# A change to a kernel

A Trainium2 kernel in Tile. Each change is traced through the code before it is run; then its result is given, and at the end why.

## The inputs

From the reference program:

~~~python
D_MODEL = 2048
BATCH = 1
SEQ = 256
DEPTH = 2
CHUNK = 64
N_A_LAYERS = DEPTH // 2
N_B_LAYERS = DEPTH - N_A_LAYERS
RWKV_HEAD = 64
RWKV_HEADS = D_MODEL // RWKV_HEAD
DECAY_LORA = 96
AAA_LORA = 96
MV_LORA = 64
GATE_LORA = 256
N_MIX = 6
LNX_EPS = 1e-5 * RWKV_HEAD
FOX_HEAD = 128
FOX_HEADS = D_MODEL // FOX_HEAD
Q_BLOCK = 128
D_FF = 4 * D_MODEL
RMS_EPS = 1e-6
kernel_name = "rwkv7_fox_yoco_hybrid"
_drawn_inputs = setup_inputs
def setup_inputs(seed: int = 0) -> dict:
    key = jax.random.key(seed)
    ks = iter(jax.random.split(key, 40))
    D = D_MODEL
    nrm = lambda shape, scale: jax.random.normal(next(ks), shape, jnp.float32) * scale
    unif = lambda shape, lo, hi: jax.random.uniform(next(ks), shape, jnp.float32, lo, hi)
    na, nb = N_A_LAYERS, N_B_LAYERS
    return {
        "x": nrm((BATCH, SEQ, D), 1.0),
        "mix_norm": 1.0 + nrm((DEPTH, D), 0.02),
        "ffn_norm": 1.0 + nrm((DEPTH, D), 0.02),
        "final_norm": 1.0 + nrm((D,), 0.02),
        "rwkv_x_mix": unif((na, N_MIX, D), 0.0, 1.0),
        "rwkv_w_rkv": nrm((na, 3, D, D), D ** -0.5),
        "rwkv_w0": unif((na, D), -6.0, -1.0),
        "rwkv_w1": nrm((na, D, DECAY_LORA), D ** -0.5),
        "rwkv_w2": nrm((na, DECAY_LORA, D), 0.5 * DECAY_LORA ** -0.5),
        "rwkv_a0": nrm((na, D), 0.1),
        "rwkv_a1": nrm((na, D, AAA_LORA), D ** -0.5),
        "rwkv_a2": nrm((na, AAA_LORA, D), AAA_LORA ** -0.5),
        "rwkv_v0": nrm((na - 1, D), 0.1),
        "rwkv_v1": nrm((na - 1, D, MV_LORA), D ** -0.5),
        "rwkv_v2": nrm((na - 1, MV_LORA, D), MV_LORA ** -0.5),
        "rwkv_g1": nrm((na, D, GATE_LORA), D ** -0.5),
        "rwkv_g2": nrm((na, GATE_LORA, D), GATE_LORA ** -0.5),
        "rwkv_k_k": 0.85 + nrm((na, D), 0.02),
        "rwkv_k_a": 1.0 + nrm((na, D), 0.02),
        "rwkv_r_k": nrm((na, RWKV_HEADS, RWKV_HEAD), 0.1),
        "rwkv_lnx_w": 1.0 + nrm((na, D), 0.02),
        "rwkv_lnx_b": nrm((na, D), 0.02),
        "rwkv_w_o": nrm((na, D, D), D ** -0.5),
        "kv_norm": 1.0 + nrm((D,), 0.02),
        "w_kvf": nrm((D, 2 * D + FOX_HEADS), D ** -0.5),
        "b_f": nrm((FOX_HEADS,), 0.1),
        "fox_w_q": nrm((nb, D, D), D ** -0.5),
        "fox_w_o": nrm((nb, D, D), D ** -0.5),
        "mlp_w_up": nrm((DEPTH, D, D_FF), D ** -0.5),
        "mlp_w_down": nrm((DEPTH, D_FF, D), D_FF ** -0.5),
    }
def setup_inputs(seed=0):
    import zlib
    import numpy as np
    out = dict(_drawn_inputs(seed))
    spreads = {}
    factors = {'final_norm': 25.468,
     'rwkv_w1': 4.344,
     'rwkv_w2': 4.286,
     'rwkv_k_k': 17.761,
     'rwkv_k_a': 4.313,
     'rwkv_lnx_w': 5.174,
     'rwkv_lnx_b': 4.873,
     'kv_norm': 16.942,
     'b_f': 2.721,
     'ffn_norm': 2.735}
    for name, (base, spread) in spreads.items():
        noise = np.random.default_rng([zlib.crc32(name.encode()), seed]).standard_normal(out[name].shape)
        drawn = base * np.exp(spread * noise) if base else spread * noise
        out[name] = __import__('jax').numpy.asarray(drawn.astype(out[name].dtype))
    for name, factor in factors.items():
        out[name] = (out[name] * factor).astype(out[name].dtype)
    return out
~~~

## The kernel

This version passes the check below. Parts that the changes do not touch are left out, as marked.

~~~python
import math
from collections import deque
from contextlib import ExitStack
import numpy as np
import concourse.bass as bass
import concourse.tile as tile
from concourse import mybir
from concourse._compat import with_exitstack
F32 = mybir.dt.float32
F32R = mybir.dt.float32r
F16 = mybir.dt.float16
AF = mybir.ActivationFunctionType
ALU = mybir.AluOpType
PSUM = bass.MemoryType.PSUM
DRAM = bass.MemoryType.DRAM
P = 128
T = 256
D = 2048
KT = D // P
FF = 4 * D
CH = 64
NCH = T // CH
NPAIR = D // P
HEADS = 16
LN_EPS = 1e-5 * 64
RMS_EPS = 1e-6
CDEC = math.exp(-0.5)
NEG = -1.0e30
WK, WSP = 2, 4
WARM = 16
VEC = ["mix0", "mix1", "ffn0", "ffn1", "fin", "kvn", "xm0", "xm1", "xm2", "xm3", "xm4", "xm5",
       "w0", "a0", "kk", "ka", "rk", "lnw", "lnb"]
VIX = {n: i for i, n in enumerate(VEC)}
C32 = {"ident": 128, "mle": 64, "mlt": 64, "nmlt": 64, "onesbd": 128, "scan": 256, "causal": 128}
C16 = {"ib0t": 64, "ids": 64, "ib0": 64, "ib1": 64, "ib2": 64, "ib3": 64, "ib4": 64, "ib5": 64}
def _offsets(d):
    o, r = 0, {}
    for k, n in d.items():
        r[k] = (o, n)
        o += n
    return r, o
C32_OFF, C32_N = _offsets(C32)
C16_OFF, C16_N = _offsets(C16)
def shape_constants():
# ... lines 45 to 53 left out
    c["scan"] = np.tile((np.arange(T) % CH != 0)[None, :], (P, 1))
# ... lines 55 to 68 left out
ENG = {
# ... lines 70 to 73 left out
MIX = {
# ... lines 75 to 77 left out
STREAMS_A = (["first", "ln", "h", "la", "lw", "mk"] + [n for u in range(8) for n in (f"gk{u}", f"prep{u}")] + ["lg", "gate"]
             + ["mr"] + [f"gr{u}" for u in range(8)] + ["mv"] + [f"gv{g}" for g in G4] + [f"inv{u}" for u in range(8)])
STREAMS_B = [f"rec{u}" for u in range(8)] + ["wo2", "wo3", "wo0", "wo1", "xl0", "xl1"] + [f"wt{g}" for g in G4]
ORDER_A = STREAMS_A
ORDER_B = STREAMS_B
class Tape:
    def __init__(self):
        self.ops = None
    def record(self, gen):
        self.ops, self.step = [], 0
        for _ in gen:
            self.step += 1
        ops, self.ops = self.ops, None
        return ops
class Tap:
    def __init__(self, tape, eng, letter):
        self._t, self._e, self._l = tape, eng, letter
    def __getattr__(self, name):
        f = getattr(self._e, name)
        def call(*a, **k):
            if self._t.ops is None:
                return f(*a, **k)
            self._t.ops.append((self._l, self._t.step, f, a, k))
        return call
def emit(stream, op):
    return op[2](*op[3], **op[4])
@with_exitstack
def trunk_kernel(ctx: ExitStack, tc: tile.TileContext, xin, vecs, bfv, c32, c16, w_rkv, w1, w2, a1, a2, g1, g2,
# ... lines 106 to 109 left out
    PE, S, V, G, Q = (Tap(tape, e, n) for e, n in ((nc.tensor, "P"), (nc.scalar, "S"), (nc.vector, "V"),
                                                   (nc.gpsimd, "G"), (nc.sync, "Q")))
    mm = PE.matmul
    act = S.activation
    dma = ldma = sdma = Q.dma_start
    cpool = ctx.enter_context(tc.tile_pool(name="const", bufs=1))
    wraw = ctx.enter_context(tc.tile_pool(name="wraw", bufs=4))
    wsp = ctx.enter_context(tc.tile_pool(name="wsp", bufs=5))
    big = ctx.enter_context(tc.tile_pool(name="big", bufs=1))
    psm = ctx.enter_context(tc.tile_pool(name="psm", bufs=4, space=PSUM))
    pss = ctx.enter_context(tc.tile_pool(name="pss", bufs=4, space=PSUM))
    dpool = ctx.enter_context(tc.tile_pool(name="scratch", bufs=1, space=DRAM))
    opA = big.tile([P, KT, 2, T], F32R, name="opA")
    opB = big.tile([P, KT, 2, T], F32R, name="opB")
    opAH, opAL, opBH, opBL = opA[:, :, 0, :], opA[:, :, 1, :], opB[:, :, 0, :], opB[:, :, 1, :]
    xT = big.tile([P, KT, T], F32, name="xT")
    xsrc = xin.rearrange("(k p) t -> p k t", p=P)
    XG = ((0, 4), (4, 8), (8, 12), (12, 14), (14, 16))
    for k0, k1 in XG:
        dma(xT[:, k0:k1, :], xsrc[:, k0:k1, :])
    vec = cpool.tile([P, len(VEC) * KT], F32, name="vec")
    dma(vec, vecs)
    k32 = cpool.tile([P, C32_N], F32, name="k32")
    dma(k32, c32)
    k16 = cpool.tile([P, C16_N], F16, name="k16")
    dma(k16, c16)
    bf = cpool.tile([HEADS, 1], F32, name="bf")
    dma(bf, bfv)
    ones = cpool.tile([P, P], F32, name="ones")
    G.memset(ones, 1.0)
    eps_r = cpool.tile([P, 1], F32, name="eps_r")
    G.memset(eps_r, RMS_EPS)
    eps_l = cpool.tile([P, 1], F32, name="eps_l")
    G.memset(eps_l, LN_EPS)
    negv = cpool.tile([P, 2 * KT], F32, name="negv")
    def C(n):
        o, m = (C32_OFF[n] if n in C32_OFF else C16_OFF[n])
        return (k32 if n in C32_OFF else k16)[:, o:o + m]
    def vcol(n, k):
        i = VIX[n] * KT + k
        return vec[:, i:i + 1]
    def cp(n, o, i):
        if ENG[n] == "S":
            S.copy(o, i)
        else:
            (V if ENG[n] == "V" else G).tensor_copy(o, i)
    def tt(n, o, a, b, op):
        (V if ENG[n] == "V" else G).tensor_tensor(o, a, b, op=op)
    def side(name):
        return pss.tile([P, 512], F32, tag="side", name=name)
    def bcast(ap, n):
        return ap[:, None, :].to_broadcast([ap.shape[0], n, ap.shape[1]])
    def load_split(src, p, nk, n, per=1, wraw=wraw, wsp=wsp):
        raw = wraw.tile([p, nk, n], F32, tag="wr", name="wr")
        if callable(src):
            src(raw)
        else:
            dma(raw, src)
        hl = []
        for k in range(0, nk, per):
            h = wsp.tile([p, per, n], F32R, tag="wh", name="wh")
            S.copy(h, raw[:, k:k + per, :])
            lo = wsp.tile([p, per, n], F32R, tag="wl", name="wl")
            V.tensor_tensor(lo, raw[:, k:k + per, :], h.bitcast(F32), op=ALU.subtract)
            hl += [(h[:, i, :], lo[:, i, :]) for i in range(per)]
        return hl
    def mm3(ps, wh, wl, xh, xl, first, last, bank_first=True):
        mm(ps, wh, xh, start=first and bank_first, stop=False, skip_group_check=True)
        mm(ps, wh, xl, start=False, stop=False, skip_group_check=True)
        mm(ps, wl, xh, start=False, stop=last, skip_group_check=True)
    def by_pair(w, k0, col):
        def load(raw):
            for q in range(2):
                dma(raw[q * CH:(q + 1) * CH], w[(k0 + q) * P:(k0 + q + 1) * P, col:col + 512]
                    .rearrange("(h v) n -> v h n", h=2))
        return load
    def gemm_steps(w, col, xh, xl, evac, ks=None, ps=None, ready=None, pairs=False):
        ks = list(range(KT)) if ks is None else list(ks)
        if ps is None:
            ps = []
        fresh = not ps
        if fresh:
            ps += [psm.tile([P, 2, T], F32, tag="mm", name="mm") for _ in range(2)]
        for k0 in ks[::2]:
            hl = load_split(by_pair(w, k0, col) if pairs else
                            w[k0 * P:(k0 + 2) * P, col:col + 512].rearrange("(k p) n -> p k n", p=P), P, 2, 512)
            for kk in range(2):
                k = k0 + kk
                assert ready is None or ready(k)
                h, lo = hl[kk]
                for m in range(4):
                    mm3(ps[m // 2][:, m % 2, :], h[:, m * P:(m + 1) * P], lo[:, m * P:(m + 1) * P],
                        xh[:, k, :], xl[:, k, :], k == ks[0] and fresh, k == KT - 1, m % 2 == 0)
                yield
        if evac is not None:
            for b in range(2):
                evac(b, ps[b])
    wide = {"n": 1}
    def wide_sums(w, col, x, wpools, per=2):
        wide["n"] += 1
        ps = [(psm if wide["n"] % 2 else pss).tile([P, 512], F32, tag="mm" if wide["n"] % 2 else "side", name="mmw")
              for _ in range(4)]
        for k0 in range(0, KT, WK):
# ... lines 213 to 225 left out
    def halves_sum(t, ps):
        for j in range(2):
            S.copy(t[:, j, :], ps[j][:, T:2 * T])
            V.tensor_tensor(t[:, j, :], ps[j][:, 0:T], t[:, j, :], op=ALU.add)
    def narrow_steps(w, col, x, evac, ks=None, ps=None, ready=None):
        ks = list(range(KT)) if ks is None else list(ks)
        ps = [] if ps is None else ps
        if not ps:
            ps += [psm.tile([P, 512], F32, tag="mm", name="mmn") for _ in range(2)]
        for k0 in ks[::4]:
# ... lines 236 to 248 left out
    def gemm_wide(w, col, x, name, pool, wpools, evac):
        ps = wide_sums(w, col, x, wpools)
        for b in range(2):
            t = pool.tile([P, 2, T], F32, tag=name, name=name, bufs=3)
            for j in range(2):
                S.copy(t[:, j, :], ps[2 * b + j][:, T:2 * T])
                V.tensor_tensor(t[:, j, :], ps[2 * b + j][:, 0:T], t[:, j, :], op=ALU.add)
            evac(b, t)
    def gemm_group(*args, **kw):
        for _ in gemm_steps(*args, **kw):
            pass
    all_ops = {}
    def record(names):
        for n in names:
            all_ops[n] = tape.record(streams[n])
            continue
            last = None
            for op in []:
                if op[0] != "P" or op[:2] != last:
                    rec.setdefault(n + op[0], deque()).append([])
                rec[n + op[0]][-1].append(op)
                last = op[:2]
    last = {}
    def replay(order):
        for n in order:
            for op in all_ops[n]:
                last[op[0]] = emit(n, op)
    def merge(*parts):
        live = [[g, n, 0] for g, n in parts]
        while live:
            s = min(live, key=lambda e: e[2] / e[1])
            try:
                next(s[0])
                s[2] += 1
            except StopIteration:
                live.remove(s)
    def chain(*gens):
        for g in gens:
            yield from g
    class Norm:
        def __init__(self, pool, name):
            self.pool, self.name = pool, name
            self.acc = pool.tile([P, 2, T], F32, tag="nacc", name="nacc")
            self.first, self.tail = True, []
        def add(self, kp, last=False):
            xs = xT[:, 2 * kp:2 * kp + 2, :]
            if last:
                self.tail.append(self.pool.tile([P, 2, T], F32, tag="nsq", name="nsq"))
# ... lines 297 to 303 left out
            else:
                sq = self.pool.tile([P, 2, T], F32, tag="nsq", name="nsq")
                act(sq, xs, AF.Square)
                G.tensor_tensor(self.acc, self.acc, sq, op=ALU.add)
        def ln(self):
            ps = side("nps")[:, 0:T]
            parts = [self.acc[:, 0, :], self.acc[:, 1, :]]
            parts += [t[:, j, :] for t in self.tail for j in range(2)]
            for j, t in enumerate(parts):
                mm(ps, ones, t, start=j == 0, stop=j == len(parts) - 1)
            self.l = self.pool.tile([P, T], F32, tag="nln", name="nln")
            act(self.l, ps, AF.Ln, bias=eps_r, scale=1.0 / D)
        def power(self, e, tag, scale=None):
            r = self.pool.tile([P, T], F32, tag=tag, name=tag)
            act(r, self.l, AF.Exp, scale=e)
            if scale is not None:
                V.tensor_scalar(r, r, scale, None, op0=ALU.mult)
            return r
    def operand(gain, kp, oh, ol):
        for k in (2 * kp, 2 * kp + 1):
            act(oh[:, k, :], xT[:, k, :], AF.Copy, scale=vcol(gain, k))
            V.scalar_tensor_tensor(ol[:, k, :], xT[:, k, :], vcol(gain, k), oh[:, k, :].bitcast(F32),
                                   op0=ALU.mult, op1=ALU.subtract)
    def split(src, oh, ol, gp=False):
        S.copy(oh, src)
        (G if gp else V).tensor_tensor(ol, src, oh.bitcast(F32), op=ALU.subtract)
    def mlp(layer, norm, pool, wpools, a, b, final):
        wide["n"] = 1
        y = pool.tile([P, 2, D], F32, tag="y", name="y", bufs=1)
        late = []
        def down_group(c, g):
            pool_, tag = ((pss, "side"), (psm, "mm"))[g // 2]
            ps = [pool_.tile([P, 512], F32, tag=tag, name="mmd") for _ in range(2)]
# ... lines 337 to 356 left out
        def finish(g):
            for j in range(2):
                kp = 2 * g + j
                tp = side("ytp").rearrange("p (k t) -> p k t", k=2)
                for kk in range(2):
                    for i in range(2):
                        n = (2 * kp + kk) * P
                        PE.transpose(tp[:, kk, i * P:(i + 1) * P], y[:, i, n:n + P], C("ident"))
                xs = xT[:, 2 * kp:2 * kp + 2, :]
                V.tensor_tensor(xs, tp, xs, op=ALU.add)
                final(kp)
        for c in range(FF // D):
            for g in range(4):
                def up_evac(i, t, g=g):
                    act(t, t, AF.Relu)
                    s = pool.tile([P, 2, T], F32, tag="ms", name="ms", bufs=3)
                    G.tensor_tensor(s, t, t, op=ALU.mult)
                    k = 4 * g + 2 * i
                    split(s, b[:, k:k + 2, 0, :], b[:, k:k + 2, 1, :])
# ... lines 376 to 379 left out
                if c == 0 and g == 3:
# ... lines 381 to 383 left out
                    rc = pool.tile([P, 2], F32, tag="rc", name="rc", bufs=1)
# ... lines 385 to 390 left out
    HA, HB = H = slice(0, 64), slice(64, 128)
    OWN, SWAP = 0, 1
    U = NPAIR // 2
    def scratch(name, w=2 * T):
        return dpool.tile([U, P, w], F32, name=name)
    s_r, s_g, s_k2, s_e3, s_at, s_b, s_k, s_y, s_zk, s_p = (
        scratch(f"s_{n}") for n in ("r", "g", "k2", "e3", "at", "b", "k", "y", "zk", "p"))
    s_v = scratch("v")
    WC = cpool.tile([P, NPAIR, NCH], F32, name="WC")
    def fl(t):
        return t.rearrange("p a b -> p (a b)") if len(t.shape) == 3 else t.rearrange("p a b c -> p (a b c)")
    def c3(t):
        return t.rearrange("p (c t) -> p c t", c=NCH)
    def c8(t):
        if len(t.shape) == 3:
            return t.rearrange("p q (c t) -> p (q c) t", c=NCH)
        return t.rearrange("p q c t -> p (q c) t")
    evpool = ctx.enter_context(tc.tile_pool(name="evac", bufs=2))
    def evac_copy(t, b, ps):
        cp(f"ev{b}", t, ps)
    def spill_evac(dst, g):
        def ev(b, ps):
            t = evpool.tile([P, 2, T], F32, tag="ev", name="ev")
            evac_copy(t, b, ps)
            sdma(dst[2 * g + b], fl(t))
        return ev
    ipctx, ppctx = ExitStack(), ExitStack()
    ip = ipctx.enter_context(tc.tile_pool(name="inv", bufs=1, reuse_waits="tile"))
    pp = ppctx.enter_context(tc.tile_pool(name="proj", bufs=1, reuse_waits="tile"))
    hT = pp.tile([P, KT, T + 1], F32, name="hT")
    dT = xT
    lnp = cpool.tile([P, 2, KT], F32, name="lnp")
    onesr = cpool.tile([P, P], F32R, name="onesr")
    def ln_steps():
        V.tensor_copy(onesr, C("onesbd"))
        V.tensor_scalar(negv[:, 0:KT], vec[:, VIX["w0"] * KT:VIX["w0"] * KT + KT], -1.0, None, op0=ALU.mult)
        V.tensor_scalar(negv[:, KT:2 * KT], vec[:, VIX["a0"] * KT:VIX["a0"] * KT + KT], -1.0, None, op0=ALU.mult)
        assert VIX["lnb"] == VIX["lnw"] + 1
        cols = vec[:, VIX["lnw"] * KT:(VIX["lnb"] + 1) * KT].rearrange("p (w u q) -> p q w u", w=2, q=2)
        for h in range(2):
            ps = side(f"lnp{h}")[:, 0:KT].rearrange("p (w u) -> p w u", w=2)
            for q in range(2):
                mm(ps[H[q]], C("ident")[H[h], H[h]], cols[H[h], q], start=True, stop=True, skip_group_check=True)
            V.tensor_copy(lnp.rearrange("p w (u h) -> p h w u", h=2)[:, h], ps)
        yield
    gh = pp.tile([P, 2, T], F32, name="gh")
    rs = gh[:, 0, :]
    def first_steps():
        G.memset(hT[:, :, 0:1], 0.0)
        warm = side("warm")
        for i in range(12):
            mm(warm[:, 0:P], ones, ones, start=True, stop=True)
        ps = side("hps")[:, 0:T]
        n = 0
        for i, (k0, k1) in enumerate(XG):
# ... lines 446 to 456 left out
        for i in range(WARM):
            mm(warm[:, 0:P], ones, ones, start=True, stop=True)
        act(rs, ps, AF.Ln, bias=eps_r, scale=1.0 / D)
        act(rs, rs, AF.Exp, scale=-0.5)
    mixed = {"h": 0, 0: 0, 1: 0, 2: 0}
    def on(n):
        return lambda k: k % MIX[n][0] < MIX[n][1]
    def h_d(k):
        V.scalar_tensor_tensor(hT[:, k, 1:], xT[:, k, :], vcol("mix0", k), rs, op0=ALU.mult, op1=ALU.mult)
        (V if k < 2 else G).tensor_tensor(dT[:, k, :], hT[:, k, 0:T], hT[:, k, 1:], op=ALU.subtract)
    def h_steps():
        for k in range(KT):
            h_d(k)
            mixed["h"] = k + 1
            yield
    def mix(n, k, fast):
        assert k < mixed["h"]
        xs = pp.tile([P, T], F32, tag="xs", name="xs", bufs=3)
        if fast:
            V.scalar_tensor_tensor(xs, dT[:, k, :], vcol(f"xm{n}", k), hT[:, k, 1:], op0=ALU.mult, op1=ALU.add)
        else:
            act(xs, dT[:, k, :], AF.Copy, scale=vcol(f"xm{n}", k))
            G.tensor_tensor(xs, xs, hT[:, k, 1:], op=ALU.add)
        return xs
    def mix_steps(n, oh, ol, fast):
        for k in range(KT):
            split(mix(n, k, fast(k)), oh[:, k, :], ol[:, k, :], ENG["mixl"] == "G")
            mixed[n] = k + 1
            yield
    def lora_in(n, w, rank, nk, fast, done):
        nm = (rank + P - 1) // P
        ps = side("lps").rearrange("p (m t) -> p m t", m=2)
        for k0 in range(0, KT, nk):
            raw = wraw.tile([P, nk, rank], F32, tag="wr", name="wr")
# ... lines 491 to 500 left out
    def sigmoid_tail(o, e):
        act(e, e, AF.Ln, bias=ones[0:e.shape[0], 0:1])
        act(o, e, AF.Exp, scale=-1.0)
    th = pp.tile([96, T], F32, name="th")
    ah = pp.tile([96, T], F32, name="ah")
    def w_done(ps):
        act(th, ps[0:96, 0, :], AF.Exp, scale=-2.0)
        sigmoid_tail(th, th)
        V.tensor_scalar(th, th, 2.0, -1.0, op0=ALU.mult, op1=ALU.add)
    def a_done(ps):
        S.copy(ah, ps[0:96, 0, :])
    def g_done(ps):
        act(gh, ps, AF.Exp, scale=-1.0)
        sigmoid_tail(gh, gh)
    def gate_steps():
        for g in range(4):
            raw = wraw.tile([P, 2, 512], F32, tag="wr", name="wr")
            dma(raw, g2[:, 512 * g:512 * g + 512].rearrange("(k p) n -> p k n", p=P))
            ev = spill_evac(s_g, g)
            for b in range(2):
                ps = psm.tile([P, 2, T], F32, tag="mm", name="mmg")
# ... lines 522 to 528 left out
    def head_sum(name, pool, x):
        h = pool.tile([P, 2 * T], F32R, tag="hsh", name="hsh", bufs=1)
        lo = pool.tile([P, 2 * T], F32R, tag="hsl", name="hsl", bufs=1)
        cp(name + "h", h, fl(x))
        tt(name + "l", lo, fl(x), h.bitcast(F32), ALU.subtract)
        ps = side(name)
        mm(ps, onesr, h, start=True, stop=False)
        mm(ps, onesr, lo, start=False, stop=True)
        return ps
    kraw = {}
    def k_evac(u):
        def ev(ps):
            kraw[u] = pp.tile([P, 2, T], F32, tag="kr", name="kr", bufs=4)
            halves_sum(kraw[u], ps)
        return ev
    def r_evac(u):
        def ev(ps):
            t = evpool.tile([P, 2, T], F32, tag="ev", name="ev")
            halves_sum(t, ps)
            sdma(s_r[u], fl(t))
        return ev
    wa = {}
    finished = set()
    def prep_steps(u):
        p0 = 2 * u
        if u % 2 == 0:
            g = u // 2
            for n, w in (("w", w2), ("a", a2)):
                wa[n] = pp.tile([96, 512], F32, tag=f"{n}2", name=f"{n}2", bufs=1)
                dma(wa[n], w[:, 512 * g:512 * g + 512])
        def tmp(tag, bufs=1):
            return pp.tile([P, 2, T], F32, tag=tag, name=tag, bufs=bufs)
# ... lines 561 to 569 left out
        for w, x, bias, dst in ((wa["w"], th, 0, cs), (wa["a"], ah, KT, a)):
# ... lines 571 to 580 left out
        act(sq, sq, AF.Exp, scale=-0.5)
# ... lines 582 to 585 left out
        e1 = pp.tile([P, 2 * NCH, CH], F32, tag="ke", name="ke")
        act(e1, c8(cs), AF.Exp, scale=-CDEC)
# ... lines 588 to 590 left out
        act(e2, cs, AF.Exp, scale=CDEC)
        k2 = tmp("kk2")
        for q in range(2):
            V.tensor_scalar(k2[:, q, :], a[:, q, :], -1.0, vcol("ka", p0 + q), op0=ALU.add, op1=ALU.mult)
        V.scalar_tensor_tensor(k2, k2, 1.0, kr, op0=ALU.add, op1=ALU.mult)
        sdma(s_k2[u], fl(k2))
        yield
        at = sq
# ... lines 599 to 608 left out
    PREP = 6
    def inv_steps(u):
        def t16(tag, bufs=2):
            return ip.tile([P, 8, CH], F16, tag=tag, name=tag, bufs=bufs)
        def prods(*jobs):
            ps = [side(j[0]).rearrange("p (c t) -> p c t", t=CH) for j in jobs]
            for c in range(8):
                for f in range(len(jobs[0][1])):
                    for j, (_, factors, si, so) in enumerate(jobs):
                        lhs, rhs = factors[f]
                        for h in range(2):
                            a, o = H[h ^ si], H[h ^ so]
                            mm(ps[j][o, c, :], lhs[a, c, :], rhs[a, c, :] if len(rhs.shape) == 3 else rhs[a],
                               start=f == 0, stop=f == len(factors) - 1, skip_group_check=True)
            return ps
        AT = ip.tile([P, 8, CH], F32, tag="AT", name="AT")
        Bi, Ki = (ip.tile([P, 8, CH], F32, tag=n, name=n) for n in ("Bi", "Ki"))
        ldma(AT.rearrange("p c t -> p (c t)"), s_at[u])
        for t, src in ((Bi, s_b), (Ki, s_k)):
# ... lines 628 to 636 left out
        cn = ip.tile([P, 8, CH], F32, tag="cn", name="cn", bufs=2)
        V.tensor_tensor(cn, gb, bcast(C("nmlt"), 8), op=ALU.mult)
        yield
        zk = ip.tile([P, 8, CH], F32, tag="zk", name="zk")
# ... lines 641 to 647 left out
        ps, = prods(("i0", ((chh, C("ids")),), OWN, OWN))
# ... lines 649 to 652 left out
        for s in range(1, 6):
# ... lines 654 to 659 left out
            X, Y = t16("X"), t16("Y")
# ... lines 661 to 663 left out
        ps, = prods(("i4", ((chh, X), (cl, X)), OWN, OWN))
# ... lines 665 to 667 left out
        ps, = prods(("i5", ((t1, Y),), OWN, OWN))
        Yf = ip.tile([P, 8, CH], F32, tag="cn", name="Yf", bufs=2)
        V.tensor_tensor(Yf, Y, ps, op=ALU.add)
        sdma(s_y[u], Yf.rearrange("p c t -> p (c t)"))
        yield
    INV = 17
    def gk(g):
        return narrow_steps(w_rkv[1], 256 * g, opB, k_evac(g), ready=lambda k: k < mixed[1])
    def gr(g):
        return narrow_steps(w_rkv[0], 256 * g, opA, r_evac(g), ready=lambda k: k < mixed[0])
    def gv(g):
        ps = [psm.tile([P, 512], F32, tag="mm", name="mmv") for _ in range(2)]
        for k0 in range(0, KT, 2):
# ... lines 681 to 691 left out
        for i in range(2):
            t = evpool.tile([P, 2, T], F32, tag="ev", name="ev")
# ... lines 694 to 700 left out
    streams, rec = {"first": first_steps(), "ln": ln_steps(), "h": h_steps(), "mk": mix_steps(1, opBH, opBL, on("k")), "mr": mix_steps(0, opAH, opAL, on("r")),
                    "mv": mix_steps(2, opBH, opBL, on("v")), "lw": lora_in(3, w1, 96, 8, on("w"), w_done),
                    "la": lora_in(4, a1, 96, 8, on("a"), a_done), "lg": lora_in(5, g1, 256, 4, on("g"), g_done),
                    "gate": gate_steps()}, {}
# ... lines 705 to 713 left out
    rp = rpctx.enter_context(tc.tile_pool(name="rec", bufs=2, reuse_waits="tile"))
    def rec_steps(u):
        p0 = 2 * u
        half = xT[:, 8 * (u % 2):8 * (u % 2) + 8, :].rearrange("p k t -> p (k t)")
        seg = half.rearrange("p (s n) -> p s n", s=4)
        R8, dg = seg[:, 0:2].rearrange("p h (c t) -> p h c t", t=CH), seg[:, 2].rearrange("p (c t) -> p c t", t=CH)
        Yf = seg[:, 3].rearrange("p (q c n) -> p q c n", q=2, c=NCH)
        RA = rp.tile([P, 2, 2, NCH, CH], F32, tag="RA", name="RA", bufs=2)
        L2 = rp.tile([P, 2, NCH, 2, 2 * CH], F32, tag="L2", name="L2", bufs=2)
        Tt = rp.tile([P, 2, NCH, 2, CH], F32, tag="Tt", name="Tt", bufs=2)
        def ld(tag, s, bufs=1):
            t = rp.tile([P, 2, T], F32, tag=tag, name=tag, bufs=bufs)
            ldma(fl(t), s[u])
            return t
        b8, k8 = c8(ld("b", s_b)), c8(ld("k", s_k))
        r, e3, k2 = ld("r", s_r), ld("e3", s_e3), ld("k2", s_k2)
        for h in range(2):
            own, other = H[h], H[1 - h]
            ldma(RA[own, h].rearrange("p q c n -> p (q c n)"), s_at[u, own])
            ldma(RA[other, h].rearrange("p q c n -> p (q c n)"), s_zk[u, other])
            ldma(Tt[other, h].rearrange("p c q n -> p (c q n)"), s_v[u, other])
        ldma(seg[:, 3], s_y[u])
        Vt = rp.tile([P, NCH, P], F32, tag="Vt", name="Vt", bufs=1)
        for h in range(2):
            ldma(Vt[H[h]].rearrange("p c n -> p (c n)"), s_v[u, H[1 - h]])
        gt = rp.tile([P, 2, T], F32, tag="gt", name="gt", bufs=1)
        for q in range(2):
            ldma(gt[H[q]], s_g[u].rearrange("(h v) (q t) -> q v h t", h=2, q=2)[q])
        for h in range(2):
            G.memset(Tt[H[h], h, 0], 0.0)
            if u < 2:
                G.memset(R8[H[1 - h], h], 0.0)
        yield
        for h in range(2):
            tt("ra", R8[H[h], h], c8(r)[H[h]], c8(e3)[H[h]], ALU.mult)
        tt("dg", dg, bcast(C("ids"), 8), WC[:, p0:p0 + 2, :].rearrange("p q c -> p (q c)")[:, :, None]
           .to_broadcast([P, 8, CH]), ALU.mult)
        yield
        for q in range(2):
            banks = [side(f"g2{h}").rearrange("p (x c t) -> p x c t", x=2, c=NCH) for h in range(2)]
            for c in range(NCH):
                n = slice((NCH * q + c) * CH, (NCH * q + c + 1) * CH)
                for x, src in ((0, b8), (1, k8)):
                    for h in range(2):
                        mm(banks[h][H[h ^ x], :, c, :], src[H[h], NCH * q + c, :], seg[H[h], h:3:2 - h, n], start=True, stop=True,
                           skip_group_check=True)
            for h in range(2):
                d, m = slice(h * CH, (h + 1) * CH), slice((1 - h) * CH, (2 - h) * CH)
                V.tensor_tensor(L2[:, q, :, h, m], banks[h][:, 0], bcast(C("mle"), NCH), op=ALU.mult)
                cp("bt", L2[:, q, :, h, d], banks[h][:, 1])
            yield
        tt("rk", fl(k2), fl(k2), fl(r), ALU.mult)
        bp = [side(f"bs{h}")[:, 0:T] for h in range(2)]
        for q in range(2):
            for h in range(2):
                mm(bp[h][H[q]], vcol("rk", p0 + q)[H[h]].to_broadcast([CH, CH]), k2[H[h], q, :], start=True,
                   stop=True, skip_group_check=True)
        vb = rp.tile([P, 2, T], F32, tag="vb", name="vb", bufs=2)
        for h in range(2):
            S.copy(vb[:, h, :], bp[h])
        yield
        def turned(name, src):
            ps = side(name).rearrange("p (h c t) -> p h c t", h=2, c=NCH)
            for c in range(NCH):
                PE.transpose(ps[:, :, c, :], src(c), C("ident"))
            return ps.rearrange("p h c t -> p h (c t)")
        V.tensor_tensor(vb, turned("vT", lambda c: Vt[:, c, :]), vb, op=ALU.mult)
        yield
        yt = rp.tile([P, NCH, 2, CH], F32, tag="yt", name="yt", bufs=1)
        for c in range(NCH):
            zt = rp.tile([P, 2, CH], F32, tag="zt", name="zt", bufs=2)
            bank = side("zyus").rearrange("p (x q n) -> p x q n", x=4, q=2)
            zp, up = bank[:, 0], bank[:, 1]
            for q in range(2):
                for h in range(2):
                    mm(bank[H[1 - h], 2 + h, q, :], R8[:, h, 4 * q + c, :], Tt[:, h, c, q, :], start=q == 0, stop=True,
                       skip_group_check=True)
            for q in range(2):
                for h in range(2):
                    mm(zp[H[h], q, :], RA[:, h, q, c, :], Tt[:, h, c, q, :], start=False, stop=True,
                       skip_group_check=True)
            if c < NCH - 1:
                sw = rp.tile([P, 2, 2, CH], F32, tag="sw", name="sw", bufs=1)
                tt("sw", sw, Tt[:, :, c], WC[:, p0:p0 + 2, c][:, None, :, None].to_broadcast([P, 2, 2, CH]), ALU.mult)
            cp("zt", zt, zp)
            yield
            for q in range(2):
                for h in range(2):
                    mm(up[H[h], q, :], Yf[H[h], q, c, :], zt[H[h], q, :], start=False, stop=True,
                       skip_group_check=True)
            cp("ua", Tt[HA, 0, c], up[HA])
            cp("ub", Tt[HB, 1, c], up[HB])
            yield
            for q in range(2):
                for h in range(2):
                    for o in (1 - h, h)[:1 + (c < NCH - 1)]:
                        mm(bank[H[o], 2 + h, q, :], L2[:, q, c, h, o * CH:(o + 1) * CH], Tt[:, h, c, q, :], start=False,
                           stop=True, skip_group_check=True)
            for h in range(2):
                if c < NCH - 1:
                    V.tensor_tensor(Tt[H[h], h, c + 1], bank[H[h], 2 + h], sw[H[h], h], op=ALU.add)
            for h in range(2):
                S.copy(yt[H[1 - h], c], bank[H[1 - h], 2 + h])
            yield
        y3 = yt.rearrange("p c q v -> p (c q) v")
        st = rp.tile([P, 8], F32, tag="st", name="st")
        V.tensor_reduce(st, y3, axis=mybir.AxisListType.X, op=ALU.add)
        V.tensor_scalar(st, st, 1.0 / 64, None, op0=ALU.mult)
        tt("ctr", y3, y3, st[:, :, None].to_broadcast([P, 8, CH]), ALU.subtract)
        sq = rp.tile([P, 8, CH], F32, tag="ysq", name="ysq", bufs=1)
        act(sq, y3, AF.Square)
        var = rp.tile([P, 8], F32, tag="var", name="var")
        V.tensor_reduce(var, sq, axis=mybir.AxisListType.X, op=ALU.add)
        yield
        act(var, var, AF.Ln, bias=eps_l, scale=1.0 / 64)
        act(var, var, AF.Exp, scale=-0.5)
        tt("yn", y3, y3, var[:, :, None].to_broadcast([P, 8, CH]), ALU.mult)
        yield
        yp = turned("yT", lambda c: yt[:, c].rearrange("p q v -> p (q v)"))
        y = rp.tile([P, 2, T], F32, tag="ysq", name="y", bufs=1)
        for h in range(2):
            act(y[:, h, :], yp[:, 1 - h, :], AF.Identity, scale=lnp[:, 0, p0 + h:p0 + h + 1],
                bias=lnp[:, 1, p0 + h:p0 + h + 1])
        V.tensor_tensor(fl(y), fl(y), fl(vb), op=ALU.add)
        yield
        tt("ygt", fl(y), fl(y), fl(gt), ALU.mult)
        split(y, opAH[:, p0:p0 + 2, :], opAL[:, p0:p0 + 2, :])
        yield
    def x_steps(i):
        for k in range(8 * i, 8 * i + 8, 4):
            ldma(xT[:, k:k + 4, :], xsrc[:, k:k + 4, :])
        yield
    def wt_steps(g):
        if g >= 2:
            for b in range(2):
                kp = 2 * g + b
                part = evpool.tile([P, 2, T], F32, tag="ev", name="part")
                ldma(fl(part), s_p[kp])
                xs = xT[:, 2 * kp:2 * kp + 2, :]
                G.tensor_tensor(xs, xs, part, op=ALU.add)
            yield
        def ev(b, ps):
            kp = 2 * g + b
            xs = xT[:, 2 * kp:2 * kp + 2, :]
            V.tensor_tensor(xs, ps, xs, op=ALU.add)
            operand("ffn0", kp, opBH, opBL)
        yield from gemm_steps(w_o, 512 * g, opAH, opAL, ev, range(12, 16), po[g] if g < 2 else None, pairs=True)
    po = [[], []]
    for u in range(U):
        streams[f"rec{u}"] = rec_steps(u)
    for i in range(2):
        streams[f"wo{i}"] = gemm_steps(w_o, 512 * i, opAH, opAL, None, range(0, 12), po[i], pairs=True)
        streams[f"wo{2 + i}"] = gemm_steps(w_o, 1024 + 512 * i, opAH, opAL, spill_evac(s_p, 2 + i), range(0, 12), pairs=True)
        streams[f"xl{i}"] = x_steps(i)
    for g in G4:
        streams[f"wt{g}"] = wt_steps(g)
    record(STREAMS_B)
    replay(ORDER_B)
    assert not any(rec.values())
    rpctx.close()
    ipctx.close()
    npool = ctx.enter_context(tc.tile_pool(name="norm", bufs=2, reuse_waits="tile"))
    norm = Norm(npool, "n0")
    norm2 = Norm(npool, "n1")
    def after0(kp):
        norm2.add(kp)
        operand("kvn", kp, opBH, opBL)
    with ExitStack() as behind, tc.tile_pool(name="msp0", bufs=WSP, reuse_waits="tile") as ms, \
            tc.tile_pool(name="mlp0", bufs=2, reuse_waits="tile") as mp:
# ... lines 883 to 887 left out
    s_c = dpool.tile([HEADS, T], F32, name="s_c")
    norm3 = Norm(npool, "n2")
    with tc.tile_pool(name="fox", bufs=2, reuse_waits="tile") as fp:
        kT = fp.tile([P, HEADS, T], F32, name="kT", bufs=1)
        vS = fp.tile([P, 2, HEADS, P], F32, name="vS", bufs=1)
        cT = fp.tile([P, 2, HEADS], F32, name="cT", bufs=1)
        def scaled(g):
            for m in (4 * g, 4 * g + 2):
                V.tensor_tensor(kT[:, m:m + 2, :], kT[:, m:m + 2, :], bcast(rkv, 2), op=ALU.mult)
        wide["n"] = 0
        for g in range(4):
# ... lines 899 to 903 left out
            if g == 2:
                norm2.ln()
                rkv = norm2.power(-0.5, "nr1")
                raw = wraw.tile([P, KT, HEADS], F32, tag="wr", name="wr")
                dma(raw, w_kvf[:, 2 * D:2 * D + HEADS].rearrange("(k p) n -> p k n", p=P))
                wg = fp.tile([P, KT, 2, HEADS], F32R, name="wg", bufs=1)
# ... lines 910 to 915 left out
                zs = fp.tile([2 * HEADS, 2 * T], F32, name="zs", bufs=1)
# ... lines 917 to 920 left out
        sel = fp.tile([2 * HEADS, HEADS], F32, name="sel", bufs=1)
        V.tensor_tensor(sel, C("ident")[0:2 * HEADS, 0:HEADS], C("ident")[0:2 * HEADS, HEADS:2 * HEADS], op=ALU.add)
# ... lines 923 to 925 left out
        z = fp.tile([HEADS, T], F32, name="z", bufs=1)
        za = fp.tile([HEADS, T], F32, name="za", bufs=1)
        V.tensor_tensor(z, zp, rkv[0:HEADS, :], op=ALU.mult)
        V.tensor_scalar(z, z, bf, None, op0=ALU.add)
        V.tensor_scalar(za, z, -1.0, None, op0=ALU.mult)
        V.tensor_tensor(za, z, za, op=ALU.max)
        act(za, za, AF.Exp, scale=-1.0)
        act(za, za, AF.Ln, bias=ones[0:HEADS, 0:1])
        V.scalar_tensor_tensor(z, z, 0.0, za, op0=ALU.min, op1=ALU.subtract)
        V.memset(za, 1.0)
        cum = fp.tile([HEADS, T], F32, name="cum", bufs=1)
        V.tensor_tensor_scan(cum, za, z, 0.0, op0=ALU.mult, op1=ALU.add)
# ... lines 938 to 943 left out
        rT = fp.tile([P, 2], F32, name="rT", bufs=1)
# ... lines 945 to 948 left out
        for g in range(4):
            ps = [psm.tile([P, 512], F32, tag="mm", name="mmv") for _ in range(2)]
# ... lines 951 to 966 left out
        def head_steps(h):
            qT = qs[h // 2][:, h % 2, :]
            csb = fp.tile([P, 3 * P], F32, tag="csb", name="csb", bufs=3)
# ... lines 970 to 976 left out
            lg = fp.tile([P, 3 * P], F32, tag="lg", name="lg", bufs=2)
            st = fp.tile([P, 8], F32, tag="fst", name="fst", bufs=4)
# ... lines 979 to 995 left out
            pt = fp.tile([P, 3 * P], F32, tag="pt", name="pt", bufs=2)
# ... lines 997 to 1001 left out
            o = fp.tile([P, T], F32, tag="o", name="o", bufs=2)
# ... lines 1003 to 1006 left out
        def q_group(g):
            def q_ev(ps):
                qT = fp.tile([P, 2, T], F32, tag="qT", name="qT", bufs=5)
                for j in range(2):
                    S.copy(qT[:, j, :], ps[j][:, T:2 * T])
                    V.tensor_tensor(qT[:, j, :], ps[j][:, 0:T], qT[:, j, :], op=ALU.add)
                V.tensor_tensor(qT, qT, bcast(rq, 2), op=ALU.mult)
                qs[g] = qT
            return narrow_steps(fox_q, 256 * g, opA, q_ev)
        def heads(g):
            live = [head_steps(4 * g + j) for j in range(4)]
            for t in range(4 + 2 * 3):
                for j in range(4):
                    if 0 <= t - 2 * j < 4:
                        next(live[j])
                yield
        po = [[], []]
# ... lines 1024 to 1029 left out
            def fo_evac(ps, kp=g):
                for j in range(2):
                    for i in range(2):
                        xs = xT[:, 2 * kp + j, :]
                        V.tensor_tensor(xs, ps[j][:, i * T:(i + 1) * T], xs, op=ALU.add)
                norm3.add(kp)
                operand("ffn1", kp, opAH, opAL)
# ... lines 1037 to 1041 left out
    with tc.tile_pool(name="msp1", bufs=WSP, reuse_waits="tile") as ms, \
            tc.tile_pool(name="mlp1", bufs=2, reuse_waits="tile") as mp:
        def after1(kp):
            norm4.add(kp, kp >= KT // 2 - 2)
            if kp == KT // 2 - 2:
                return
            for k in range(2 * kp if kp < KT // 2 - 1 else 2 * kp - 2, 2 * kp + 2):
                act(xT[:, k, :], xT[:, k, :], AF.Copy, scale=vcol("fin", k))
        mlp(1, norm3, mp, (wraw, ms), opA, opB, after1)
        norm4.ln()
        rp = side("rf")[:, 0:T]
        act(rp, norm4.l, AF.Exp, scale=-0.5)
# ... lines 1054 to 1060 left out
def prepare(inputs):
    a = {k: np.asarray(v) for k, v in inputs.items()}
    def cols(v):
        return np.ascontiguousarray(np.asarray(v, np.float32).reshape(KT, P).T)
    rows = [a["mix_norm"][0], a["mix_norm"][1], a["ffn_norm"][0], a["ffn_norm"][1], a["final_norm"], a["kv_norm"]]
# ... lines 1066 to 1089 left out
def build(nc, arrays):
    args = []
    for name, v in arrays.items():
        args.append(nc.dram_tensor(f"in_{name}_dram", v.shape, mybir.dt.from_np(v.dtype), kind="ExternalInput").ap())
    args.append(nc.dram_tensor("out_0_dram", (D, T), F32, kind="ExternalOutput").ap())
    with tile.TileContext(nc) as tc:
        trunk_kernel(tc, *args)
def kernel(**inputs):
    import concourse.bacc as _bacc
    from concourse.bass_utils import run_bass_kernel_spmd as _run
    arrays = prepare(inputs)
    nc = _bacc.Bacc("TRN2", target_bir_lowering=False, num_devices=1)
    build(nc, arrays)
    r = _run(nc, [{f"in_{k}_dram": v for k, v in arrays.items()}], core_ids=[0])
    return np.ascontiguousarray(r.results[0]["out_0_dram"].T)[None]
~~~

## The check

Each version is built for the chip and then run in the instruction-level simulator with its race detector on. The run must end, and the outputs must be finite and agree with the reference within bounds. A version can fail by a data race, a semaphore race, a deadlock, NaN or inf, wrong values, a read of memory that it has not written, or a refusal by the build. The simulator fills memory that was never written with NaN and refuses most reads of bytes that still belong to an earlier tile. Tile gives a tile its slot at its first write; tiles of one tag take their slots in the order in which the code first writes them, while other ready work may be reordered; a deadlock over slots is found when the kernel is built.

## Change 1, to the kernel above

~~~diff
--- before.py
+++ after.py
@@ -177,13 +177,7 @@
         mm(ps, wh, xh, start=first and bank_first, stop=False, skip_group_check=True)
         mm(ps, wh, xl, start=False, stop=False, skip_group_check=True)
         mm(ps, wl, xh, start=False, stop=last, skip_group_check=True)
-    def by_pair(w, k0, col):
-        def load(raw):
-            for q in range(2):
-                dma(raw[q * CH:(q + 1) * CH], w[(k0 + q) * P:(k0 + q + 1) * P, col:col + 512]
-                    .rearrange("(h v) n -> v h n", h=2))
-        return load
-    def gemm_steps(w, col, xh, xl, evac, ks=None, ps=None, ready=None, pairs=False):
+    def gemm_steps(w, col, xh, xl, evac, ks=None, ps=None, ready=None):
         ks = list(range(KT)) if ks is None else list(ks)
         if ps is None:
             ps = []
@@ -191,8 +185,7 @@
         if fresh:
             ps += [psm.tile([P, 2, T], F32, tag="mm", name="mm") for _ in range(2)]
         for k0 in ks[::2]:
-            hl = load_split(by_pair(w, k0, col) if pairs else
-                            w[k0 * P:(k0 + 2) * P, col:col + 512].rearrange("(k p) n -> p k n", p=P), P, 2, 512)
+            hl = load_split(w[k0 * P:(k0 + 2) * P, col:col + 512].rearrange("(k p) n -> p k n", p=P), P, 2, 512)
             for kk in range(2):
                 k = k0 + kk
                 assert ready is None or ready(k)
@@ -419,19 +412,11 @@
     pp = ppctx.enter_context(tc.tile_pool(name="proj", bufs=1, reuse_waits="tile"))
     hT = pp.tile([P, KT, T + 1], F32, name="hT")
     dT = xT
-    lnp = cpool.tile([P, 2, KT], F32, name="lnp")
     onesr = cpool.tile([P, P], F32R, name="onesr")
     def ln_steps():
         V.tensor_copy(onesr, C("onesbd"))
         V.tensor_scalar(negv[:, 0:KT], vec[:, VIX["w0"] * KT:VIX["w0"] * KT + KT], -1.0, None, op0=ALU.mult)
         V.tensor_scalar(negv[:, KT:2 * KT], vec[:, VIX["a0"] * KT:VIX["a0"] * KT + KT], -1.0, None, op0=ALU.mult)
-        assert VIX["lnb"] == VIX["lnw"] + 1
-        cols = vec[:, VIX["lnw"] * KT:(VIX["lnb"] + 1) * KT].rearrange("p (w u q) -> p q w u", w=2, q=2)
-        for h in range(2):
-            ps = side(f"lnp{h}")[:, 0:KT].rearrange("p (w u) -> p w u", w=2)
-            for q in range(2):
-                mm(ps[H[q]], C("ident")[H[h], H[h]], cols[H[h], q], start=True, stop=True, skip_group_check=True)
-            V.tensor_copy(lnp.rearrange("p w (u h) -> p h w u", h=2)[:, h], ps)
         yield
     gh = pp.tile([P, 2, T], F32, name="gh")
     rs = gh[:, 0, :]
@@ -441,7 +426,6 @@
         for i in range(12):
             mm(warm[:, 0:P], ones, ones, start=True, stop=True)
         ps = side("hps")[:, 0:T]
-        n = 0
         for i, (k0, k1) in enumerate(XG):
             sq = hT[:, k0:k1, 1:]
             if i % 2 == 0:
@@ -733,12 +717,11 @@
             ldma(RA[other, h].rearrange("p q c n -> p (q c n)"), s_zk[u, other])
             ldma(Tt[other, h].rearrange("p c q n -> p (c q n)"), s_v[u, other])
         ldma(seg[:, 3], s_y[u])
-        Vt = rp.tile([P, NCH, P], F32, tag="Vt", name="Vt", bufs=1)
-        for h in range(2):
-            ldma(Vt[H[h]].rearrange("p c n -> p (c n)"), s_v[u, H[1 - h]])
-        gt = rp.tile([P, 2, T], F32, tag="gt", name="gt", bufs=1)
+        Vt = rp.tile([P, NCH, 2, CH], F32, tag="Vt", name="Vt", bufs=2)
         for q in range(2):
-            ldma(gt[H[q]], s_g[u].rearrange("(h v) (q t) -> q v h t", h=2, q=2)[q])
+            for h in range(2):
+                ldma(Vt[H[q], :, h, :], s_v[u, H[1 - h]].rearrange("t (c q n) -> t c q n", c=NCH, q=2)[:, :, q, :])
+        gt = ld("gt", s_g)
         for h in range(2):
             G.memset(Tt[H[h], h, 0], 0.0)
             if u < 2:
@@ -763,30 +746,27 @@
                 cp("bt", L2[:, q, :, h, d], banks[h][:, 1])
             yield
         tt("rk", fl(k2), fl(k2), fl(r), ALU.mult)
-        bp = [side(f"bs{h}")[:, 0:T] for h in range(2)]
-        for q in range(2):
-            for h in range(2):
-                mm(bp[h][H[q]], vcol("rk", p0 + q)[H[h]].to_broadcast([CH, CH]), k2[H[h], q, :], start=True,
-                   stop=True, skip_group_check=True)
-        vb = rp.tile([P, 2, T], F32, tag="vb", name="vb", bufs=2)
-        for h in range(2):
-            S.copy(vb[:, h, :], bp[h])
+        bp = side("bs")[:, 0:8].rearrange("p (c h) -> p c h", h=2)
+        for c in range(NCH):
+            for q in range(2):
+                for h in range(2):
+                    mm(bp[H[q], c, h:h + 1], k2[H[h], q, c * CH:(c + 1) * CH], vcol("rk", p0 + q)[H[h]], start=True,
+                       stop=True, skip_group_check=True)
+        V.tensor_tensor(Vt, Vt, bp[:, :, :, None].to_broadcast([P, NCH, 2, CH]), op=ALU.mult)
         yield
         def turned(name, src):
             ps = side(name).rearrange("p (h c t) -> p h c t", h=2, c=NCH)
             for c in range(NCH):
-                PE.transpose(ps[:, :, c, :], src(c), C("ident"))
+                PE.transpose(ps[:, :, c, :], src[:, c].rearrange("p h v -> p (h v)"), C("ident"))
             return ps.rearrange("p h c t -> p h (c t)")
-        V.tensor_tensor(vb, turned("vT", lambda c: Vt[:, c, :]), vb, op=ALU.mult)
-        yield
         yt = rp.tile([P, NCH, 2, CH], F32, tag="yt", name="yt", bufs=1)
         for c in range(NCH):
             zt = rp.tile([P, 2, CH], F32, tag="zt", name="zt", bufs=2)
             bank = side("zyus").rearrange("p (x q n) -> p x q n", x=4, q=2)
             zp, up = bank[:, 0], bank[:, 1]
-            for q in range(2):
-                for h in range(2):
-                    mm(bank[H[1 - h], 2 + h, q, :], R8[:, h, 4 * q + c, :], Tt[:, h, c, q, :], start=q == 0, stop=True,
+            for h in range(2):
+                for q in range(2):
+                    mm(bank[H[q], 3 - q, h, :], R8[:, h, 4 * q + c, :], Tt[:, h, c, q, :], start=h == 0, stop=True,
                        skip_group_check=True)
             for q in range(2):
                 for h in range(2):
@@ -804,16 +784,20 @@
             cp("ua", Tt[HA, 0, c], up[HA])
             cp("ub", Tt[HB, 1, c], up[HB])
             yield
-            for q in range(2):
-                for h in range(2):
-                    for o in (1 - h, h)[:1 + (c < NCH - 1)]:
-                        mm(bank[H[o], 2 + h, q, :], L2[:, q, c, h, o * CH:(o + 1) * CH], Tt[:, h, c, q, :], start=False,
+            if c < NCH - 1:
+                for q in range(2):
+                    for h in range(2):
+                        mm(bank[H[h], 2 + h, q, :], L2[:, q, c, h, h * CH:(h + 1) * CH], Tt[:, h, c, q, :], start=False,
                            stop=True, skip_group_check=True)
+            for h in range(2):
+                for q in range(2):
+                    mm(bank[H[q], 3 - q, h, :], L2[:, q, c, h, (1 - h) * CH:(2 - h) * CH], Tt[:, h, c, q, :],
+                       start=False, stop=True, skip_group_check=True)
             for h in range(2):
                 if c < NCH - 1:
                     V.tensor_tensor(Tt[H[h], h, c + 1], bank[H[h], 2 + h], sw[H[h], h], op=ALU.add)
-            for h in range(2):
-                S.copy(yt[H[1 - h], c], bank[H[1 - h], 2 + h])
+            for q in range(2):
+                S.copy(yt[H[q], c], bank[H[q], 3 - q])
             yield
         y3 = yt.rearrange("p c q v -> p (c q) v")
         st = rp.tile([P, 8], F32, tag="st", name="st")
@@ -829,12 +813,11 @@
         act(var, var, AF.Exp, scale=-0.5)
         tt("yn", y3, y3, var[:, :, None].to_broadcast([P, 8, CH]), ALU.mult)
         yield
-        yp = turned("yT", lambda c: yt[:, c].rearrange("p q v -> p (q v)"))
+        yp = turned("yT", yt)
         y = rp.tile([P, 2, T], F32, tag="ysq", name="y", bufs=1)
-        for h in range(2):
-            act(y[:, h, :], yp[:, 1 - h, :], AF.Identity, scale=lnp[:, 0, p0 + h:p0 + h + 1],
-                bias=lnp[:, 1, p0 + h:p0 + h + 1])
-        V.tensor_tensor(fl(y), fl(y), fl(vb), op=ALU.add)
+        for q in range(2):
+            act(y[:, q, :], yp[:, q, :], AF.Identity, scale=vcol("lnw", p0 + q), bias=vcol("lnb", p0 + q))
+        V.tensor_tensor(y, turned("vT", Vt), y, op=ALU.add)
         yield
         tt("ygt", fl(y), fl(y), fl(gt), ALU.mult)
         split(y, opAH[:, p0:p0 + 2, :], opAL[:, p0:p0 + 2, :])
@@ -857,13 +840,13 @@
             xs = xT[:, 2 * kp:2 * kp + 2, :]
             V.tensor_tensor(xs, ps, xs, op=ALU.add)
             operand("ffn0", kp, opBH, opBL)
-        yield from gemm_steps(w_o, 512 * g, opAH, opAL, ev, range(12, 16), po[g] if g < 2 else None, pairs=True)
+        yield from gemm_steps(w_o, 512 * g, opAH, opAL, ev, range(12, 16), po[g] if g < 2 else None)
     po = [[], []]
     for u in range(U):
         streams[f"rec{u}"] = rec_steps(u)
     for i in range(2):
-        streams[f"wo{i}"] = gemm_steps(w_o, 512 * i, opAH, opAL, None, range(0, 12), po[i], pairs=True)
-        streams[f"wo{2 + i}"] = gemm_steps(w_o, 1024 + 512 * i, opAH, opAL, spill_evac(s_p, 2 + i), range(0, 12), pairs=True)
+        streams[f"wo{i}"] = gemm_steps(w_o, 512 * i, opAH, opAL, None, range(0, 12), po[i])
+        streams[f"wo{2 + i}"] = gemm_steps(w_o, 1024 + 512 * i, opAH, opAL, spill_evac(s_p, 2 + i), range(0, 12))
         streams[f"xl{i}"] = x_steps(i)
     for g in G4:
         streams[f"wt{g}"] = wt_steps(g)
~~~

### Trace

1. The hunks, in order.
- `by_pair` and `pairs` go; `gemm_steps` always loads `(k p) n -> p k n` into tag `wr`.
- `lnp` and its matmuls in `ln_steps` (side tiles `lnp0`, `lnp1`) go.
- `n = 0` in `first_steps` goes.
- `Vt` becomes `[P, NCH, 2, CH]`, `bufs=2`, four DMAs; `gt` comes from `ld("gt", s_g)`.
- The two `bs{h}` side tiles become one tile `side("bs")[:, 0:8]` with 16 one-column matmuls; `vb` goes; `Vt` is scaled in place.
- `turned` takes a tile; the `vT` step moves to the end.
- In bank `zyus` the y outputs move from `bank[H[1-h], 2+h, q]` to `bank[H[q], 3-q, h]`, with `start=h == 0`.
- The `L2` matmuls split into a state loop and a y loop; the `yt` copies read `bank[H[q], 3-q]`.
- The affine reads `vcol("lnw")`, `vcol("lnb")`; `y` gets `turned("vT", Vt)`.
- The `w_o` calls lose `pairs=True`.

2. Layout into `w_o`. After `turned("yT", yt)` the partitions are `(h v)` and the free index is `q`, so `y[:, q, :]` is channel tile `p0+q` in plain order. The plain weight load, `vcol("lnw", p0+q)` and `ld("gt", s_g)` all use that order: `s_g[u]` holds `fl(t)` with `t` shaped `[P, 2, T]`, as `spill_evac` wrote it. Is `lnp` read anywhere else? Its only printed reader, the affine `act`, is replaced. The `scale` and `bias` columns of `vec` are fp32 `[P,1]` SBUF pointers, written by `dma(vec, vecs)` at the start. These four hunks agree with one another.

3. `n = 0`. The rest of the `XG` loop in `first_steps` is left out; the printed context lines use `sq`, `i`, `k0`, `k1` only. The verdict does not rest on this hunk.

4. `Vt` loads. `Tt[other, h]` reads `s_v[u, other]` as `(c q n)`, so rows `H[1-h]` of `s_v[u]` hold head `h`. The new load puts head `h`, pair `q` at `Vt[H[q], c, h, :]`: 64 partitions × 4 runs of 64 fp32 (256 B), last dim contiguous, partitions from dim 0. For q, h in {0,1}² all 128 × 512 elements are written before the multiply reads them. `Vt` stays live from the first step of `rec_steps(u)` to the last; `replay` emits rec0 to rec7 one after another, so two slots leave the reader of trip u never behind the writer of trip u+2. Space: `Vt` grows from 2048 B to 4096 B per partition, `vb` (2 × 2048 B) goes, `lnp` (128 B) goes. The total shrinks.

5. The `zyus` bank, columns in fp32: x=0 is 0–127 (`zp`), x=1 is 128–255 (`up`), x=2 is 256–383, x=3 is 384–511. New y regions: q=0 gives partitions 0–63, columns 384–511; q=1 gives partitions 64–127, columns 256–383. State regions: h=0 gives partitions 0–63, columns 256–383; h=1 gives partitions 64–127, columns 384–511. No overlap. Flags on trip c: (h0,q0) with `start` clears bits on quadrants 0–1, (h0,q1) with `start` clears quadrants 2–3, then (h1,q0) and (h1,q1) write columns whose bits are clear and overwrite. `zp`, `up` and the state products follow with clear bits; the y `L2` products add onto the `R8` products, whose bits no later `start` clears. `R8` and `L2` operands span all 128 partitions, so these matmuls use one row tile. On c=3 the state loop is skipped and the y loop runs, matching the old `(1 - h, h)[:1]`. The slice `(1-h)*CH:(2-h)*CH` is the old `o = 1-h`. This hunk computes the same sums in the new places.

6. The `up` matmuls read `Yf[H[h]]`, a row tile at 0 or 64, and write `up[H[h]]`: each row tile has its own quadrants. They are unchanged.

7. The new `bs` matmuls. The line is `mm(bp[H[q], c, h:h + 1], k2[H[h], q, c*CH:(c+1)*CH], vcol("rk", p0 + q)[H[h]], start=True, stop=True, ...)`. Both operands start at partition `64h`, so the row tile is `h`; the output starts at `64q`, so the column tile is `q`. K=64, M=64, N=1. By hand:
- c=0, q=0, h=0: rows 0–63, output partitions 0–63, column 0.
- c=0, q=0, h=1: rows 64–127, output partitions 0–63, column 1.
- c=0, q=1, h=0 and h=1: partitions 64–127, columns 0 and 1.
- c=2, q=0: columns 4 and 5 on partitions 0–63, again from rows 0 and 64.
- c=3, q=1: columns 6 and 7 on partitions 64–127.

All eight columns lie in the first 32 bytes of one bank.

8. Do the flags or coverage break? Each matmul is its own group; a later `start` clears bits and leaves data, so earlier columns survive. All 128 × 8 elements are written before `V.tensor_tensor(Vt, Vt, bp...)`, which has one PSUM input and fp32 SBUF operands. The value is the sum over head `h` of `k2·r·rk` per token, as before. Values and coverage hold.

9. Does anything keep the h=0 and h=1 matmuls apart? They are adjacent on TensorE, h being the innermost loop, come from different row tiles, and write the same bank and the same two quadrants. The Trainium skill, "PSUM — Partial Sum Buffer", states that different row tiles may not access one bank at the same time, that software must synchronise them, and that such writes into one bank × quadrant gave error 1004 or, at one or two columns, silently wrong sums. The Trainium skill, "TensorE: Matmul & The Clock Gate", states that matmuls start and end in program order, yet those in distinct row groups run concurrently, starting a few nanoseconds apart. Program order therefore does not separate the writes in time. The two write disjoint columns, no other engine's instruction stands between them, and Tile gives two TensorE instructions queue order only. The removed lines closed this: `bp = [side(f"bs{h}") ...]` gave each row tile its own tile and bank, as `banks = [side(f"g2{h}") ...]` still does. The new code has eight such pairs per trip, the first in rec0 at c=0, q=0: a PSUM bank conflict.

10. The tail. `yp` and `turned("vT", Vt)` each take a side slot of four; `yp` is read by the two `act` calls, `vT` by one add with a single PSUM input and shape `[P, 2, T]` matching `y`. Side demand in `rec_steps` falls from two `bs` tiles to one. The transposes read `[128,128]` views and write the same pattern as before. `y` shares tag `ysq` with `sq`, whose last reader, the `var` reduce, precedes it. Slots cannot cycle here.

11. Weighing. Layouts, flags, space and slots close in steps 2, 4, 5, 8 and 10. The one fault is step 9: writes from row tiles 0 and 64 into one bank × quadrant, back to back, on every trip of `rec_steps`. It is met in rec0, well before any output is compared, and wrong values would only be its consequence. The forecast is a data race in the form of a PSUM bank conflict on `bs`; a refusal at build for the same pair is the lesser alternative.

Verdict before the run: it fails with a data race (chance of passing: 14 in 100).

### Result

The version failed with a data race.

~~~text
PsumBankConflict: PSUM bank conflict (core 0): PE WRITE(bs_6969) and the earlier PE WRITE(bs_6969) both use PSUM bank 5, partitions 0-31, and nothing orders them: the earlier instruction is PE instruction #6745 and engine PE is only synchronized with PE instructions through #6727. PSUM collision: two Tensor Engine matmuls from different row tiles (stationary operands at SBUF partitions 0 and 64, tiling mode 64x64) write the same PSUM bank quadrant (partitions 0-63 and 0-63) without ordering. The PE array runs different row tiles of one tiling mode concurrently; on trn2 this is NRT error 1004 (PSUM_COLLISION) at 4 or more fp32 columns per matmul and silently wrong sums at 1-2 columns.
Prior Instruction I-7464 :  PE Matmult wait:S[Pool_49]>=29 out=[dt.float32@bs_6969_set:[[512, 64], [1, 1]]] in=[dt.float32@vec_84_set+256:[[304, 64], [1, 1]], dt.float32@k2_6962_set:[[512, 64], [1, 64]]] start_tensor_calc=True stop_tensor_calc=True tile_size=(64, 64) tile_position=(0, 0) 
Current Instruction I-7465 :  PE Matmult out=[dt.float32@bs_6969_set+1:[[512, 64], [1, 1]]] in=[dt.float32@vec_84_set+19712:[[304, 64], [1, 1]], dt.float32@k2_6962_set+32768:[[512, 64], [1, 64]]] start_tensor_calc=True stop_tensor_calc=True tile_size=(64, 64) tile_position=(64, 0) 
~~~

## Trying a fix

Step 9 found this fault: tile `bs_6969`, bank 5, takes I-7464 at tile position (0, 0) and I-7465 at (64, 0) with no wait. A repair must give each row tile `h` its own bank; the token-by-token multiply can stay, done per head.

~~~diff
--- before.py
+++ after.py
@@ -747,11 +747,12 @@
             yield
         tt("rk", fl(k2), fl(k2), fl(r), ALU.mult)
-        bp = side("bs")[:, 0:8].rearrange("p (c h) -> p c h", h=2)
+        bp = [side(f"bs{h}")[:, 0:NCH] for h in range(2)]
         for c in range(NCH):
             for q in range(2):
                 for h in range(2):
-                    mm(bp[H[q], c, h:h + 1], k2[H[h], q, c * CH:(c + 1) * CH], vcol("rk", p0 + q)[H[h]], start=True,
+                    mm(bp[h][H[q], c:c + 1], k2[H[h], q, c * CH:(c + 1) * CH], vcol("rk", p0 + q)[H[h]], start=True,
                        stop=True, skip_group_check=True)
-        V.tensor_tensor(Vt, Vt, bp[:, :, :, None].to_broadcast([P, NCH, 2, CH]), op=ALU.mult)
+        for h in range(2):
+            V.tensor_tensor(Vt[:, :, h, :], Vt[:, :, h, :], bp[h][:, :, None].to_broadcast([P, NCH, CH]), op=ALU.mult)
         yield
         def turned(name, src):
~~~

Row tile 0 now writes only `bs0` and row tile 64 only `bs1`, two live tiles in two banks. Each gets 128 × 4 values before its multiply, and the two multiplies cover all of `Vt`. Side demand returns to two of four slots, as in the passing kernel. What remains is a fault that the first one hid, in the new `Vt` layout or the moved `zyus` outputs; both close on paper, so a pass is likely. Chance of passing: 90 in 100.

The patched version passed the check.

The run confirms that splitting `bs` by head passes the check; the patched version was not run on a chip. The patch cures the fault: the writes from the two row tiles go to two banks, with no wait added. It gives up the single `bs` tile, for a second side slot and a second multiply of `Vt`. The "must" of the try is too strict: a wait that orders the writes of the two row tiles would meet the rule as well. The moved `zyus` outputs and the new `Vt` layout passed along with it; no run tested either alone.

## Why change 1 failed

The rule stands in the message and in the Trainium skill, "PSUM — Partial Sum Buffer": two row tiles of one tiling mode must not write one bank × quadrant unless software orders them. Before the change, `bp = [side(f"bs{h}")[:, 0:T] for h in range(2)]` protected these lines. On a chip, wrong sums without an error are to be expected: these matmuls write one column each, the size at which the skill page reports silently wrong sums (not run for this kernel).

The trace in hindsight. Step 9 decided it, on the indices of step 7, and its eight pairs per trip recount as 4 × 2. One detail is false, and nothing rests on it: step 4 keeps `Vt` live to the last step of `rec_steps(u)`, but its last reader, `turned("vT", Vt)`, stands in the step before the last. The result settles step 11's doubt: the build accepted the kernel and the conflict arose in the run. The message fixes the trip by its offsets: `vec_84_set+256` is `vcol("rk", 0)`, since `rk` is entry 16 of `VEC` and `KT` is 16, so `p0 + q` is 0 and the trip is rec0, as step 9 said. Step 3 met left-out lines of `first_steps` and rested nothing on them; step 4 inferred the layout of `s_v` from its reader, the writer in `gv` being left out. The patched version differs from the failing one only at `bp`, the matmuls that write it and the multiply that reads it.

To carry over. When a change lets matmuls from different row tiles write one PSUM tile, list for each pair of them with nothing that orders it, adjacent or not, the start partition of the operands and the bank and quadrant of the output. Writes from different row tiles of one tiling mode need separate banks, separate quadrants, or a wait or an explicit drain that orders them, even at disjoint columns.
